# A change to a kernel

A Trainium2 kernel in raw Bass. Each change is traced through the code before it is run; then its result is given, and at the end why.

## The inputs

From the reference program:

~~~python
D_MODEL = 2048
BATCH = 1
SEQ = 256
DEPTH = 1
N_META = 16
NORM_EPS = 1e-6
L2_EPS = 1e-6
GDN_HEADS = 8
GDN_DK = 128
GDN_DV = 128
GDN_CONV = 4
GDN_CHUNK = 64
MLA_HEADS = 8
MLA_Q_LORA = 768
MLA_KV_LORA = 512
MLA_D_NOPE = 128
MLA_D_ROPE = 64
MLA_DV = 128
ROPE_THETA = 10000.0
ATTN_BLOCK = 128
RWKV_HEADS = 16
RWKV_N = 64
RWKV_W = RWKV_HEADS * RWKV_N
RWKV_DECAY_LORA = 64
RWKV_A_LORA = 64
RWKV_G_LORA = 160
RWKV_LN_EPS = 64e-5
RWKV_IN = 3 * RWKV_W + RWKV_DECAY_LORA + RWKV_A_LORA + RWKV_G_LORA
N_BRANCH = 3
BRANCH_W = 1024
N_GROUPS = 4
EXPERTS_PER_GROUP = 8
N_EXPERTS = N_GROUPS * EXPERTS_PER_GROUP
TOP_K = 2
D_EXPERT = 512
MOE_BLOCK = 128
GDN_QK = GDN_HEADS * GDN_DK
GDN_VW = GDN_HEADS * GDN_DV
IN_SPLITS = (GDN_QK, GDN_QK, GDN_VW, GDN_VW, GDN_HEADS, GDN_HEADS,
             MLA_Q_LORA, MLA_KV_LORA, MLA_D_ROPE, RWKV_IN, N_BRANCH * D_MODEL)
D_IN = sum(IN_SPLITS)
kernel_name = 'hybrid_gdn_mla_rwkv7_hmoe'
F32 = jnp.float32
~~~

The reference program's inputs, by name, type and shape:

~~~text
x: float32 [1, 256, 2048]
meta_tokens: float32 [16, 2048]
norm_mix: float32 [1, 2048]
w_in: float32 [1, 2048, 14960]
gdn_conv: float32 [1, 4, 3072]
gdn_a_log: float32 [1, 8]
gdn_dt_bias: float32 [1, 8]
gdn_norm: float32 [1, 128]
mla_q_norm: float32 [1, 768]
mla_w_q_up: float32 [1, 768, 1536]
mla_kv_norm: float32 [1, 512]
mla_w_kv_up: float32 [1, 512, 2048]
rwkv_mu: float32 [1, 3360]
rwkv_w0: float32 [1, 1024]
rwkv_w2: float32 [1, 64, 1024]
rwkv_a0: float32 [1, 1024]
rwkv_a2: float32 [1, 64, 1024]
rwkv_g2: float32 [1, 160, 1024]
rwkv_k_k: float32 [1, 1024]
rwkv_k_a: float32 [1, 1024]
rwkv_r_k: float32 [1, 16, 64]
rwkv_ln_w: float32 [1, 1024]
rwkv_ln_b: float32 [1, 1024]
w_branch: float32 [1, 3, 1024, 2048]
w_out: float32 [1, 2048, 2048]
norm_ffn: float32 [1, 2048]
w_router_group: float32 [1, 2048, 4]
b_router_group: float32 [1, 4]
w_router_expert: float32 [1, 2048, 32]
b_router_expert: float32 [1, 32]
w_exp_gate: float32 [1, 32, 2048, 512]
w_exp_up: float32 [1, 32, 2048, 512]
w_exp_down: float32 [1, 32, 512, 2048]
norm_final: float32 [2048]
~~~

## The kernel

This version passes the check below. Parts that the changes do not touch are left out, as marked.

~~~python
from contextlib import ExitStack
import numpy as np
import concourse.bass as bass
from concourse import mybir
ALU = mybir.AluOpType
ACT = mybir.ActivationFunctionType
AX = mybir.AxisListType
F32 = mybir.dt.float32
I32 = mybir.dt.int32
U32 = mybir.dt.uint32
ds = bass.ds
D, SEQ, META = 2048, 256, 16
T = SEQ + META
PAD = 16
TP = T + PAD
C = 32
NC = TP // C
KT = D // 128
GH = 8
GQ = GH // 4
RH = 16
RQ = RH // 4
QL, KVL, ROPE, MH = 768, 512, 64, 8
BR = 1024
EPS = 1e-6
RLN_EPS = 64e-5
NE, NG, EPG, DE = 32, 4, 8, 512
CAP = 64
# ... lines 29 to 36 left out
    def __init__(self, widths):
        self.at, self.width, n = {}, {}, 0
        for name, w in widths:
            self.at[name], self.width[name] = n, w
            n += w
        self.n = n
PAR = Columns([("norm_mix", 16), ("conv", 96), ("alog", 2), ("dtb", 2), ("gdn_norm", 1), ("qnorm", 6),
               ("kvnorm", 4), ("mu", 24), ("mu_wa", 1), ("mu_g1", 1), ("mu_g2", 1), ("w0", 8), ("a0", 8),
               ("k_k", 8), ("k_a", 8), ("r_k", 8), ("ln_w", 8), ("ln_b", 8)])
CON = Columns([("ident", 128), ("bd_le", 128), ("bd_gt", 128), ("bd_one", 128), ("ones", 128),
# ... lines 47 to 49 left out
def constants():
# ... lines 51 to 53 left out
    def put(name, a):
        a = np.asarray(a, np.float32).reshape(len(a), -1)
        out[:len(a), CON.at[name]:CON.at[name] + CON.width[name]] = a
# ... lines 57 to 85 left out
    put("scan", np.tile((np.arange(TP) % C != 0)[None], (128, 1)))
    put("iota8", np.tile(np.arange(8)[None], (128, 1)))
    put("iota32", np.tile(np.arange(32)[None], (128, 1)))
    put("slot", np.tile((p % CAP)[None], (128, 1)))
# ... lines 90 to 92 left out
    def put(name, a):
        out[:a.shape[0], PAR.at[name]:PAR.at[name] + PAR.width[name]] = a
    def cols(a):
        return np.ascontiguousarray(a.reshape(-1, 128).T)
# ... lines 97 to 112 left out
N_SMALL, N_QKV, N_QUP, N_KVUP, N_Z, N_RKV, N_LORA = 0, 15, 39, 47, 51, 59, 83
N_MERGE = 86
N_OUT = N_MERGE + 72
M_SMALL, M_QKV, M_QUP, M_KVUP, M_Z, M_RKV, M_LORA = 0, 15, 39, 55, 75, 83, 107
M_MERGE = 131
M_OUT = M_MERGE + 96
# ... lines 119 to 133 left out
BRANCHES = (1, 0, 2)
def program(nc, x, meta, par, con, w_in, w_q_up, w_kv_up, w2, a2, g2, w_branch, w_out,
            norm_ffn, norm_final, w_rg, w_re, b_rg, b_re, e_gate, e_up, e_down, out):
    nc_dram = {}
    def dram(name, shape, dt=F32):
        return nc.dram_tensor(name, shape, dt, kind="Internal").ap()
# ... lines 140 to 143 left out
    with ExitStack() as ctx:
        def sem(name):
            return ctx.enter_context(nc.semaphore(name))
        arena = ctx.enter_context(nc.sbuf_tensor("arena", [128, 53200], F32))
        psum = [ctx.enter_context(nc.psum_tensor(f"bank{i}", [128, 512], F32)) for i in range(8)]
        place = [0]
        def view(at, *shape):
            n = int(np.prod(shape))
            a = arena[:, at:at + n]
            if len(shape) == 2:
                a = a.rearrange("p (a b) -> p a b", a=shape[0])
            if len(shape) == 3:
                a = a.rearrange("p (a b c) -> p a b c", a=shape[0], b=shape[1])
            if len(shape) == 4:
                a = a.rearrange("p (a b c d) -> p a b c d", a=shape[0], b=shape[1], c=shape[2])
            return a
        def new(*shape):
            at = place[0]
            place[0] += int(np.prod(shape))
            assert place[0] <= 53200, place[0]
            return view(at, *shape)
        CONST = new(CON.n)
        PARAM = new(PAR.n)
        def con_(name, rows=128):
            return CONST[0:rows, CON.at[name]:CON.at[name] + CON.width[name]]
        def par_(name, j=0, rows=128):
            return PARAM[0:rows, PAR.at[name] + j:PAR.at[name] + j + 1]
        ident = con_("ident")
        stats = new(400)
        A_RING = place[0]
        ring = new(4, 2048)
        HT = new(KT, T)
        A_Y = place[0]
        Y = new(3, 8, SEQ)
        A_MG = place[0]
        MG = new(KT, SEQ)
        W0 = place[0]
        Z = ZR = new(8, SEQ)
        CV = new(24, TP)
        AT = new(NC, GQ, C)
        AM = new(NC, GQ, C)
        TT = new(NC, GQ, C)
        DT = new(NC * GQ, C)
        DA = new(NC * GQ, C)
        S = new(8, 128)
        KD = new(2, GQ, 128)
        VB = new(2, GQ, 128)
        R = new(GQ, 128)
        VN = new(GQ, 128)
        O1 = new(GQ, 128)
        GU = view(A_MG + 3072, NC * GQ, C)
        BT = new(NC, 4)
        GS_ = new(8, NC * GQ)
        GL = new(NC * GQ, 4)
        A_SQ = place[0]
        SQ = new(2, TP)
        RN = new(2, TP)
        GM = view(A_SQ, NC * GQ, 4)
        A_RAW = place[0]
        RAW = new(24, TP)
        A_TAIL = place[0]
        CQKV = new(10, T)
        KPE = new(T)
        LR = new(3, TP)
        BA = new(TP)
        KN = view(A_RAW, 8, T)
        VT = view(A_RAW + 8 * T, 3, 1024)
        QN = view(A_Y + 2 * 8 * SEQ, 8, SEQ)
        QPE = view(A_MG, 8, SEQ)
        A_MT = A_MG + 8 * SEQ
        SS = view(A_MT, 2, T)
        PX = view(A_MT + 2 * T, 2, T)
        PT = view(A_MT + 4 * T, 2, 384)
        IA = view(A_MG, 1024)
        IU = view(A_MG + 1024, 1024)
        IT = view(A_MG + 2048, 1024)
        GU2 = view(A_MG + 2048, NC * GQ, C)
        O = view(A_MG, 8, GQ, 128)
# ... lines 222 to 229 left out
        pdone = sem("products_done")
        pev = sem("products_evacuated")
        s_csq = sem("latent_squared")
        s_csqf = sem("latent_square_read")
        s_crt = sem("latent_rooted")
        s_cn = sem("latent_normed")
        s_lr = sem("lora_mixed")
        s_conv = sem("conv_done")
# ... lines 238 to 240 left out
        a_pt, a_pc, a_o, a_oc = sem("probs_turned"), sem("probs_copied"), sem("heads_out"), sem("heads_kept")
        XT = view(W0, 2, D)
        XM = view(W0 + 2 * D, D)
        XJ = view(W0 + 3 * D, D)
# ... lines 245 to 252 left out
        k_su, k_s, k_o1, k_oo = sem("state_increments"), sem("state_updated"), sem("state_outputs"), sem("chunk_outputs")
        k_n, k_nr, k_t, k_y = sem("o_squares"), sem("o_roots"), sem("o_normed"), sem("o_turned")
        k_yd = sem("gdn_output")
        raw_free = sem("raw_pads_zeroed_again")
        SCQ = 128.0 ** -0.5
        INC = ((2, 0), (3, 0), (6, 256), (7, 256))
        QK = CV.rearrange("p (a h) t -> p a h t", a=3)
        def grow(j):
            return GS_[:, j, :]
# ... lines 262 to 271 left out
            for h in range(4):
                pool.dma_start(TT.rearrange("p c q s -> p (c q) s")[32 * h:32 * h + 32],
                             gdn_u.rearrange("(h c) (s t) -> h s c t", h=4, s=C)[h]).then_inc(d_ul, 16)
        def rkv_block(pe, j):
            in_block(pe, N_RKV + j, M_RKV + j)
        def rkv_evac(act, j):
            evac(act, M_RKV + j, RAW[:, j, PAD:TP])
        def pe_gdn(pe):
            pe.wait_ge(a_oc, 16)
            pe.wait_ge(a_pc, 16)
            for c in range(NC):
# ... lines 283 to 289 left out
            pe.matmul(psum[6][:, 96:114], con_("bd_one"), g, start=True, stop=True)
            pe.matmul(psum[6][:, 128:200], con_("ones"), GM.rearrange("p a b -> p (a b)"), start=True, stop=True).then_inc(b_p, 1)
            GUf = GU.rearrange("p a b -> p (a b)")
            for a in range(2):
# ... lines 294 to 300 left out
            for i in range(16):
# ... lines 302 to 304 left out
                if i >= 2:
                    pe.wait_ge(l_rt, i - 1)
                pe.matmul(psum[4 + i % 2][:, 0:TP], con_("ones"), SQ[:, i % 2, :], start=True, stop=True).then_inc(l_ss, 1)
                if i % 4 == 3:
                    rkv_block(pe, i // 4)
# ... lines 310 to 315 left out
                                   QK[:, 1, h, C * c:C * c + C], QK[:, 0:2, h, C * c:C * c + C],
                                   start=True, stop=True, tile_position=(0, 32 * (h % 4)))
                mm.then_inc(g_a, 1)
            for j in range(4, 13):
                rkv_block(pe, j)
            def tokens(c):
                if c:
                    pe.wait_ge(k_tc, c)
                for a in range(2):
                    for h in range(8):
                        at = 256 * a + 128 * (h // 4)
                        mm = pe.matmul(psum[4][32 * (h % 4):32 * (h % 4) + 32, at:at + 128], QK[:, 1 + a, h, C * c:C * c + C],
                                       ident, start=True, stop=True, tile_position=(0, 32 * (h % 4)))
                mm.then_inc(k_tok, 1)
# ... lines 330 to 332 left out
            for c in range(NC):
# ... lines 334 to 366 left out
                        mm = pe.matmul(psum[7][p, at:at + 128], AT[p, c, h // 4, :], VN[p, h // 4, :], start=True, stop=True,
                                       tile_position=(32 * (h % 4), 32 * (h % 4)))
                    mm.then_inc(k_t, 1)
                rkv_block(pe, 13 + c)
            rkv_block(pe, 22)
            rkv_block(pe, 23)
            pe.wait_ge(k_n, 3)
            for g in range(4):
                if g >= 2:
# ... lines 376 to 379 left out
        def act_gdn(act):
            act.wait_ge(s_conv, 24)
            act.activation(Z, ZR, ACT.Silu)
            for a in range(3):
# ... lines 384 to 408 left out
            for i in range(17):
                if i < 16:
                    if i >= 2:
                        act.wait_ge(l_ss, i - 1)
                    act.activation(SQ[:, i % 2, :], CV[:, i, :], ACT.Square).then_inc(l_sq, 1)
                if i:
                    act.wait_ge(l_ss, i)
                    if i > 2:
                        act.wait_ge(l_n, i - 2)
                    act.activation(RN[:, (i - 1) % 2, :], psum[4 + (i - 1) % 2][:, 0:TP], ACT.Sqrt, bias=con_("eps")).then_inc(l_rt, 1)
                    if i % 4 == 0:
                        act.wait_ge(raw_free, 1)
                        rkv_evac(act, i // 4 - 1)
            for j in range(4, 13):
                rkv_evac(act, j)
            def keep(c):
                act.wait_ge(k_tok, c + 1)
                if c >= 2:
                    act.wait_ge(k_su, c - 1)
                    act.wait_ge(k_r, c - 1)
                for q in range(GQ):
                    act.activation(KD[:, c % 2, q, :], psum[4][:, 128 * q:128 * q + 128], ACT.Copy,
                                   scale=grow(3)[:, 2 * c + q:2 * c + q + 1])
                    act.activation(VB[:, c % 2, q, :], psum[4][:, 256 + 128 * q:384 + 128 * q], ACT.Copy,
                                   scale=grow(0)[:, 2 * c + q:2 * c + q + 1])
                act.drain().then_inc(k_tc, 1)
            keep(0)
            for c in range(NC):
# ... lines 437 to 442 left out
                if c:
                    if c > 1:
                        act.wait_ge(k_oo, c - 1)
                    for q in range(GQ):
                        act.activation(O1[:, q, :], psum[5][:, 256 + 128 * q:384 + 128 * q], ACT.Copy,
                                       scale=grow(5)[:, 2 * c + q:2 * c + q + 1])
                    act.drain().then_inc(k_o1, 1)
                if c + 1 < NC:
                    keep(c + 1)
                rkv_evac(act, 13 + c)
            rkv_evac(act, 22)
            rkv_evac(act, 23)
            act.wait_ge(k_n, 1)
            act.activation(stats[:, 40:56], stats[:, 24:40], ACT.Sqrt, scale=1.0 / 128, bias=con_("eps")).then_inc(k_nr, 1)
        def invert(v, A, U, tmp, z):
            for t in range(1, C):
                a = A[:, :, t, 0:t].unsqueeze(2).broadcast_to([72, z, t, t])
                w = tmp[:, 0:z * t * t].rearrange("p (z s k) -> p z s k", z=z, s=t)
                if z == 1:
                    v.tensor_tensor(w[:, 0], U[:, 0, 0:t, 0:t], a[:, 0], ALU.mult)
                else:
                    for y in range(z):
                        v.tensor_tensor(w[:, y], U[:, y, 0:t, 0:t], a[:, y], ALU.mult)
                v.drain()
                for y in range(z):
                    v.tensor_reduce(U[:, y, 0:t, t:t + 1], w[:, y], AX.X, ALU.add)
                v.drain()
        def unit(v, U, z):
            v.memset(U, 0.0)
            v.drain()
            v.memset(U.rearrange("p (z a) -> p z a", z=z)[:, :, 0:C * C:C + 1], 1.0)
            v.drain()
        def v_gdn(v):
            v.wait_ge(a_oc, 16)
            v.memset(RAW[:, :, 0:PAD], 0.0).then_inc(raw_free, 1)
            v.wait_ge(b_t, 1)
            v.tensor_copy(BT.rearrange("p a b -> p (a b)"), psum[6][:, 0:36])
            v.drain()
# ... lines 481 to 508 left out
            for i in range(16):
                v.wait_ge(l_rt, i + 1)
                v.reciprocal(RN[:, i % 2, :], RN[:, i % 2, :])
                v.drain()
                v.tensor_tensor(CV[:, i, :], CV[:, i, :], RN[:, i % 2, :], ALU.mult).then_inc(l_n, 1)
            unit(v, IU[0:72], 1)
            for c in range(NC):
# ... lines 516 to 570 left out
        CW = float(np.exp(-0.5))
        XR = view(W0, 3, 8, TP)
        XR24 = view(W0, 24, TP)
        SG = view(W0 + 24 * TP, 8, TP)
        CS = view(W0 + 32 * TP, 8, TP)
        RA = view(W0 + 40 * TP, 8, TP)
        RG = view(W0 + 48 * TP, 8, SEQ)
        PC = view(W0 + 48 * TP + 8 * SEQ, 8, NC)
        assert W0 + 48 * TP + 8 * SEQ + 8 * NC <= A_RAW
        T1, T2, T3 = (view(A_RAW + 8 * TP * i, 8, TP) for i in range(3))
        BON = Y[:, 2]
        BPR = view(W0 + 32 * TP, 8, SEQ)
        GB = view(A_TAIL, 2, SEQ)
        BB = view(A_TAIL + 512, 2, SEQ)
        IT2 = view(A_TAIL + 1024, 2 * 31 * 31)
        YO = view(A_TAIL + 1024, NC - 1, RQ, 64)
# ... lines 587 to 589 left out
        SR = view(A_RAW + 1152, RQ, 64)
        SK = view(A_RAW + 1408, RQ, 64)
        RS = view(A_RAW + 1664, 8, 64)
        BK = view(A_RAW + 8 * TP, 2, RQ, 2, 64)
        VV = view(A_RAW + 8 * TP + 1024, 2, RQ, 64)
        YD = view(W0 + 16 * TP, 32, 64)
        YT = view(A_RAW + 8 * TP, 8, SEQ)
        RK = arena[:, W0:W0 + 48 * TP].rearrange("p (a h t) -> p a h t", a=2, h=24)[:, :, 0:8, :]
# ... lines 598 to 609 left out
        mg_in, mg_done = sem("merge_inputs"), sem("merged")
        xh, h2s = sem("residual_loaded"), sem("residual_added")
        U_SUMS, U_EXPS, U_PREP, U_CHAIN = 4, 7, 10, 20
        FILL = [U_CHAIN + 2 * c if c < 3 else U_CHAIN + 3 + c for c in range(NC)]
        FILL2 = [U_CHAIN + 2 * c + 1 if c < 3 else None for c in range(NC)]
        def half(h):
            return slice(64 * (h % 2), 64 * (h % 2) + 64)
        def quad(h):
            return slice(32 * (h % 4), 32 * (h % 4) + 32)
        def sp_rest(sp, load):
# ... lines 620 to 623 left out
            win = w_in.rearrange("(k p) n -> p k n", p=128)
            def merge_loads(turn, s):
                b = BRANCHES[turn]
                wb = w_branch[b].rearrange("(k p) n -> p k n", p=128)
                for pair in range(4):
                    n = N_MERGE + 24 * turn + 12 * s + 3 * pair
                    at = BR * s + 256 * pair
                    load_w(n, wb[:, :, at:at + 256], 8, 256)
                    for j in range(2):
                        load_w(n + 1 + j, win[:, :, IN0_GATE + D * b + at + 128 * j:IN0_GATE + D * b + at + 128 * (j + 1)], 16, 128)
            def load_w(n, src, k, width):
                load(n, src, ring[:, n % 4, :].rearrange("p (k n) -> p k n", k=k))
# ... lines 636 to 641 left out
        def pe_rest(pe):
# ... lines 643 to 688 left out
            def tokens(c):
                if c:
                    pe.wait_ge(r_tk, c)
                    pe.wait_ge(r_st, c)
                t = slice(C * c, C * c + C)
                for h in range(RH):
                    i, q = h // 2, h // 4
                    for j, src in enumerate((T3[half(h), i, t], XR[half(h), 1, i, t], XR[half(h), 2, i, t])):
                        b, at = (psum[4], 128 * q + 64 * j) if j < 2 else (psum[5], 64 * q)
                        mm = pe.matmul(b[quad(h), at:at + 64], src, ident[half(h), half(h)], start=True, stop=True,
                                       tile_position=(64 * (h % 2), 32 * (h % 4)))
                mm.then_inc(r_tok, 1)
# ... lines 701 to 749 left out
                    mm.then_inc(r_yp, 1)
                if c + 1 < NC:
                    tokens(c + 1)
            pe.wait_ge(r_yn, 1)
            for g in range(2):
                for c in range(4 * g, 4 * g + 4):
                    for h in range(RH):
                        mm = pe.matmul(psum[4 + 2 * g + (h % 4) // 2][half(h), 128 * (c % 4) + 32 * (h // 4):128 * (c % 4) + 32 * (h // 4) + 32],
                                       YD[quad(h), 4 * c + h // 4, :], ident[quad(h), quad(h)], start=True, stop=True,
                                       tile_position=(32 * (h % 4), 64 * (h % 2)))
                mm.then_inc(r_yt, 1)
            pe.wait_ge(r_y, 1)
            pe.sem_inc(e_used, 2)
            for u in range(32, 48):
                merge_block(pe, u)
            pe.wait_ge(mg_done, 48)
            pe.sem_inc(e_used, 1)
            def turn_sum(p):
                pe.wait_ge(f_pn, p + 1)
                if p >= 2:
                    pe.wait_ge(f_tc, p - 1)
                for k in range(2):
                    for a in range(2):
                        mm = pe.transpose(psum[4 + p % 2][:, 256 * k + 128 * a:256 * k + 128 * a + 128],
                                          HN[:, a, 256 * p + 128 * k:256 * p + 128 * k + 128], ident)
                mm.then_inc(f_t, 1)
            def logits(p):
                pe.wait_ge(f_tc, p + 1)
                for a in range(2):
                    for k in range(2):
                        mm = pe.matmul(psum[6 + a][:, 0:36], HNT[:, p % 2, k, 128 * a:128 * (a + 1)], WR[:, 2 * p + k, :],
                                       start=p == 0 and k == 0, stop=p == 7 and k == 1)
                mm.then_inc(f_lg, 1)
# ... lines 783 to 807 left out
        def weights1(eng, n):
            eng.wait_ge(wld[n % 4], 16 * (n // 4 + 1) + (16 if n % 4 == N_LORA % 4 else 0))
        def merge_block(pe, u):
            turn, blk = divmod(u, 16)
            b = BRANCHES[turn]
            pair, j = divmod(blk, 2)
            n = N_MERGE + 24 * turn + 3 * pair
            m = M_MERGE + 2 * u
            weights1(pe, n + 1 + j)
            wg = ring[:, (n + 1 + j) % 4, :].rearrange("p (k n) -> p k n", k=KT)
            dense(pe, m, [(128, SEQ, wg[:, k, :], HT[:, k, META:T], k == 0, k == KT - 1) for k in range(KT)])
            weights1(pe, n)
            wb = ring[:, n % 4, :].rearrange("p (k n) -> p k n", k=8)
            dense(pe, m + 1, [(128, SEQ, wb[:, k, 128 * j:128 * (j + 1)], Y[:, b, k, :], k == 0, k == 7) for k in range(8)])
        def merge_evac(act, u):
            m = M_MERGE + 2 * u
            if u >= 2:
                act.wait_ge(mg_done, u - 1)
            evac(act, m, GB[:, u % 2, :], ACT.Sigmoid, cols=SEQ)
            evac(act, m + 1, BB[:, u % 2, :], cols=SEQ)
        def out_load(act, p):
            n = N_OUT + 2 * p
            act.wait_ge(pdone, uses_with(n - 3))
            for a in range(2):
                act.dma_start(ring[:, (n + a) % 4, :].rearrange("p (k n) -> p k n", k=8),
                              w_out.rearrange("(k p) n -> p k n", p=128)[:, 8 * a:8 * a + 8, 256 * p:256 * (p + 1)]
                              ).then_inc(wld[(n + a) % 4], 16)
        def act_rest(act):
            act.wait_ge(s_lr, 1)
            act.activation(LR[0:64, 0, PAD:TP], LR[0:64, 0, PAD:TP], ACT.Tanh)
            act.activation(LR[:, 1, PAD:TP], LR[:, 1, PAD:TP], ACT.Sigmoid)
# ... lines 839 to 851 left out
            for i in range(8):
                act.wait_ge(r_kss, i + 1)
                act.activation(T3[:, i, :], psum[4 + i % 2][:, 0:TP], ACT.Sqrt, bias=con_("eps")).then_inc(r_krt, 1)
            for u in range(U_SUMS, U_EXPS):
                merge_evac(act, u)
# ... lines 857 to 864 left out
            def keep(c):
                act.wait_ge(r_tok, c + 1)
                if c == 0:
                    act.wait_ge(q_uw, 16)
                if c >= 2:
                    act.wait_ge(r_up, c - 1)
                    act.wait_ge(r_yp, c - 2) if c > 2 else None
                act.activation(BK[:, c % 2], psum[4][:, :].rearrange("p (q a n) -> p q a n", q=4, a=2), ACT.Copy)
                act.activation(VV[:, c % 2], psum[5][:, 0:256].rearrange("p (q n) -> p q n", q=4), ACT.Copy)
                act.drain().then_inc(r_tk, 1)
            keep(0)
            for c in range(NC):
# ... lines 877 to 885 left out
                if FILL2[c] is not None:
                    merge_evac(act, FILL2[c])
                if c:
                    act.wait_ge(r_yp, c)
                    act.activation(YO[:, c - 1].rearrange("p a b -> p (a b)"), psum[2][:, 0:256], ACT.Copy).then_inc(r_yo, 1)
                if c + 1 < NC:
                    keep(c + 1)
            act.wait_ge(r_v1, 1)
            act.activation(stats[:, 96:128], stats[:, 96:128], ACT.Sqrt, scale=1.0 / 64, bias=con_("rln_eps")).then_inc(r_v2, 1)
            for u in range(32, 48):
                merge_evac(act, u)
                if u == 32:
                    act.wait_ge(r_y, 1)
# ... lines 899 to 921 left out
        def bc(name, n, j=0):
            at = PAR.at[name] + j
            return PARAM[:, at:at + 8].unsqueeze(2).broadcast_to([128, 8, n])
# ... lines 925 to 1068 left out
        HN = view(A_RING + 8192 + 4096, 2, D)
        HNT = view(A_RING + 8192 + 8192, 2, 2, SEQ)
        FN = view(W0, D)
        WR = view(W0 + D, KT, 36)
        RB = stats[:, 200:236]
        A_RS = A_RING + 6912
        LG = view(A_RS + 36, 2, 36)
# ... lines 1076 to 1079 left out
        GH_ = view(A_RS + 164, 2, 4)
        E8 = view(A_RS + 172, 2, 8)
        O01 = view(A_RS + 188, 2, 2, NE)
        OS = view(A_RS + 316, 2, NE)
        RKM = view(A_RS + 380, 2, NE + 2)
        WTE = view(A_RS + 448, 2, NE)
        W1 = view(A_RS + 512, 2, NE)
        WT = view(A_RS + 652, 2, 2)
        RC = view(A_RS + 656, 8)
        RI = view(A_RS + 664, 4).bitcast(I32)
        SEL = view(A_RS + 680, 2, 2, CAP)
        SELW = view(A_RS + 936, 2, 128)
        GE = view(A_RS + 1192, 2, NG, EPG)
        assert A_RS + 1192 + 64 <= A_RING + 8192
        SELT = view(A_RING + 8192 + 8192, 2, 2 * 128)
        XG = view(A_RING + 5888, 1024)
        YS = view(A_RING + 4864, 1024)
        XGT = view(A_RING, 2, 8, 128)
        SL = view(A_RING + 2048, 256)
        AA = view(A_RING + 2304, 256)
        ATT = view(A_RING + 2560, 2, 128)
        A_E = 53200 - 4 * 8192
        ering = view(A_E, 4, 8192)
        NF = view(A_RING + 2816, D)
        OUT = view(A_E + 8192, 2, D)
        OJ = view(A_E + 8192 + 4096, 2, D)
# ... lines 1106 to 1120 left out
        AHEAD = 2
        def rounds(eng):
            eng.wait_ge(f_rd, 1)
            return eng.value_load(RI[0:1, 0:1], min_val=1, max_val=SEQ // CAP)
# ... lines 1125 to 1150 left out
        def pe_moe(pe):
# ... lines 1152 to 1157 left out
            pe.matmul(psum[5][:, 64:96], con_("ones"), OS[:, 0], start=True, stop=False)
            pe.matmul(psum[5][:, 64:96], con_("ones"), OS[:, 1], start=False, stop=True).then_inc(f_rk, 1)
            pe.sem_inc(x_tt, 1)
            pe.wait_ge(f_hn, 1)
            def gather(r, n, buf):
                at = r * (NE + 1) + n
                pe.wait_ge(x_sel, r * (NE + AHEAD) + n + 1)
                if not (isinstance(r, int) and isinstance(n, int)):
                    pe.wait_ge(x_gt, at)
                for q in range(2):
                    for a in range(2):
                        for m in range(2):
                            mm = pe.matmul(psum[q][64 * m:64 * m + 64, :], SEL[:, buf, a, :], HN[:, a, 1024 * m + 512 * q:1024 * m + 512 * (q + 1)],
                                           start=a == 0, stop=a == 1, tile_position=(0, 64 * m), skip_group_check=True)
                mm.then_inc(x_gp, 1)
            def turn(r, n):
                pe.wait_ge(x_gk, r * (NE + 1) + n + 1)
                for j in range(8):
                    mm = pe.transpose(psum[j // 4][:, 128 * (j % 4):128 * (j % 4) + 128], XG[:, j:1024:8], ident)
                mm.then_inc(x_t, 1)
            def combine(at, k, buf):
                a, q = divmod(k, 2)
                if k == 0:
                    pe.wait_ge(x_y1, at + 1)
                    pe.wait_ge(x_y2, at + 1)
                    pe.wait_ge(x_st, at + 1)
                pe.wait_ge(x_cd, at * 4 + (k + 1))
                for m in range(2):
                    mm = pe.matmul(psum[3 + 3 * m][:, :], SELT[64 * m:64 * m + 64, buf, 128 * a:128 * a + 128],
                                   YS[64 * m:64 * m + 64, 512 * q:512 * (q + 1)], start=True, stop=True, tile_position=(64 * m, 0))
                mm.then_inc(x_c, 1)
# ... lines 1189 to 1239 left out
        def act_moe(act):
            act.wait_ge(f_sr, 1)
            act.activation(stats[:, 132:134], stats[:, 130:132], ACT.Sqrt, scale=1.0 / D, bias=con_("eps")).then_inc(f_rt, 1)
            act.wait_ge(f_rc, 1)
            act.wait_ge(f_t, 8)
# ... lines 1245 to 1255 left out
            def keep(r, n, buf):
                at = r * (NE + 1) + n
                act.wait_ge(x_gp, at + 1)
                if not (isinstance(r, int) and isinstance(n, int)):
                    act.wait_ge(x_t, at)
                for a in range(2):
                    act.activation(XG[:, 512 * a:512 * (a + 1)], psum[a][:, :], ACT.Copy)
                act.drain().then_inc(x_gk, 1)
                act.wait_ge(x_t, at + 1)
                act.wait_ge(e_used, (r * NE + n) * 3 + 1)
                for a in range(2):
                    act.activation(XGT[:, buf, 4 * a:4 * a + 4, :].rearrange("p a b -> p (a b)"), psum[a][:, :], ACT.Copy)
                act.drain().then_inc(x_gt, 1)
# ... lines 1269 to 1287 left out
            for a in range(2):
                act.wait_ge(z_sm, a + 1)
                act.activation(OJ[:, a, :], H2[:, a, :], ACT.Square, accum_out=stats[:, 140 + a:141 + a])
                act.drain()
                act.activation(stats[:, 142 + a:143 + a], stats[:, 140 + a:141 + a], ACT.Sqrt, scale=1.0 / D, bias=con_("eps")).then_inc(z_rt, 1)
        def v_moe(v):
            v.memset(G8, -3e38)
# ... lines 1295 to 1375 left out
            def select(r, n, buf):
                if not isinstance(n, int):
                    v.wait_ge(x_gp, r * (NE + 1) + (n - 1))
                elif not isinstance(r, int):
                    v.wait_ge(x_gp, r * (NE + 1))
                for a in range(2):
                    rank = RKM[:, a, n:n + 1] if isinstance(n, int) else RKM[:, a, ds(n, 1)]
                    v.tensor_scalar(SEL[:, buf, a, :], con_("slot")[:, 0:CAP], rank, None, ALU.is_equal)
                v.drain().then_inc(x_sel, 1)
            def add(at, k):
                a, q = divmod(k, 2)
                v.wait_ge(x_c, at * 4 + (k + 1))
                for m in range(2):
                    h = H2[:, a, 1024 * m + 512 * q:1024 * m + 512 * (q + 1)]
                    mm = v.tensor_tensor(h, h, psum[3 + 3 * m][:, :], ALU.add)
                v.drain().then_inc(x_cd, 1)
# ... lines 1392 to 1432 left out
        STOP = program.stop
        @block.sync
        def _(sp):
# ... lines 1436 to 1439 left out
            win = w_in.rearrange("(k p) n -> p k n", p=128)
            def load(n, src, dst=None, turn=0, need=None):
                if n >= 4:
                    sp.wait_ge(pdone, (uses_with(n - 4) if need is None else need) + 4 * turn)
                sp.dma_start(ring[:, n % 4, :].rearrange("p (k n) -> p k n", k=src.shape[1]) if dst is None else dst,
                             src).then_inc(wld[n % 4], 16)
            def win_block(n, at, width):
                load(n, win[:, :, at:at + width], ring[:, n % 4, 0:KT * width].rearrange("p (k n) -> p k n", k=KT))
# ... lines 1448 to 1477 left out
            sp_rest(sp, load)
        def dense(pe, m, products, turn=0):
            if m >= 2:
                pe.wait_ge(pev, m - 1 + 4 * turn)
            for rows, cols, lhs, rhs, first, last in products:
                mm = pe.matmul(psum[m % 2][0:rows, 0:cols], lhs, rhs, start=first, stop=last)
            mm.then_inc(pdone, 1)
            return mm
        def weights(eng, n, turn=0):
            eng.wait_ge(wld[n % 4], 16 * (n // 4 + 1) + 16 * turn)
        def in_block(pe, n, m, width=128, lo=0, turn=0):
            weights(pe, n, turn)
            w = ring[:, n % 4, 0:KT * width].rearrange("p (k n) -> p k n", k=KT)
            dense(pe, m, [(width, T - lo, w[:, k, :], HT[:, k, lo:T], k == 0, k == KT - 1) for k in range(KT)],
                  turn)
        @block.tensor
        def _(pe):
# ... lines 1495 to 1504 left out
            pe.wait_ge(ht_ready, KT)
            for n in range(15):
                in_block(pe, n, n, {0: 16, 11: 64, 14: 32}.get(n, 128))
            with pe.Fori(0, 3) as i:
                for j in range(8):
                    in_block(pe, N_QKV + j, M_QKV + j, turn=2 * i)
            for i in range(10):
                pe.wait_ge(s_csq, i + 1)
                b = psum[6 if i < 6 else 7]
                pe.matmul(b[:, 0:T], con_("ones"), SQ[:, i % 2, 0:T], start=i in (0, 6), stop=i in (5, 9)).then_inc(s_csqf, 1)
            pe.wait_ge(s_cn, 10)
            for h in range(8):
                n, m = N_QUP + h, M_QUP + 2 * h
                weights(pe, n)
                w = ring[:, n % 4, 0:6 * 192].rearrange("p (k n) -> p k n", k=6)
                dense(pe, m, [(128, SEQ, w[:, k, 0:128], CQKV[:, k, META:T], k == 0, k == 5) for k in range(6)])
                dense(pe, m + 1, [(64, SEQ, w[:, k, 128:192], CQKV[:, k, META:T], k == 0, k == 5)
                                  for k in range(6)])
            for j in range(4):
# ... lines 1524 to 1531 left out
            for i in range(5):
                pe.wait_ge(pev, M_QUP + 4 * i + 4 if i < 4 else M_SMALL + 12)
                if i >= 2:
                    pe.wait_ge(s_rotd, i - 1)
# ... lines 1536 to 1540 left out
            for i in range(17):
# ... lines 1542 to 1552 left out
                if i >= 1:
# ... lines 1554 to 1562 left out
                    if i_ >= 1:
                        pe.wait_ge(a_oc, i_)
                    pe.matmul(psum[7][:, 0:128], VT[0:META, 0, 128 * h:128 * (h + 1)], PT[0:META, i_ % 2, 256:384],
                              start=True, stop=False)
# ... lines 1567 to 1575 left out
            pe_rest(pe)
        def evac(act, m, dst, func=ACT.Copy, rows=128, cols=T, turn=0, **kw):
            act.wait_ge(pdone, m + 1 + 4 * turn)
            act.activation(dst, psum[m % 2][0:rows, 0:cols], func, **kw).then_inc(pev, 1)
        @block.scalar
        def _(act):
# ... lines 1582 to 1586 left out
            act.drain()
            act.activation(XJ[0:META, :], XM[0:META, :], ACT.Square, accum_out=stats[0:META, 2:3]).then_inc(sq0, 1)
            act.drain()
            act.activation(stats[:, 4:7], stats[:, 0:3], ACT.Sqrt, scale=1.0 / D, bias=con_("eps")).then_inc(rt0, 1)
            for k in range(KT):
                act.wait_ge(ht_t, k + 1)
                act.activation(HT[:, k, :], psum[4 + k % 4][:, 0:T], ACT.Copy, scale=par_("norm_mix", k)).then_inc(ht_ready, 1)
            act.wait_ge(zeroed, 2)
            for n in range(15):
                dst = {0: BA[0:16, PAD:TP], 11: KPE[0:64], 12: LR[:, 0, PAD:TP], 13: LR[:, 1, PAD:TP],
                       14: LR[0:32, 2, PAD:TP]}.get(n, CQKV[:, max(n - 1, 0) % 10, :])
                evac(act, n, dst, rows={0: 16, 11: 64, 14: 32}.get(n, 128))
            act.drain()
            for i in range(10):
                if i >= 2:
                    act.wait_ge(s_csqf, i - 1)
                act.activation(SQ[:, i % 2, 0:T], CQKV[:, i, :], ACT.Square).then_inc(s_csq, 1)
                if i == 1:
                    with act.Fori(0, 3) as r:
                        for j in range(8):
                            evac(act, M_QKV + j, RAW[:, ds(r * 8 + j, 1), PAD:TP], turn=2 * r)
            act.wait_ge(s_csqf, 10)
            act.activation(RN[:, 0, 0:T], psum[6][:, 0:T], ACT.Sqrt, scale=1.0 / QL, bias=con_("eps")).then_inc(s_crt, 1)
            act.activation(RN[:, 1, 0:T], psum[7][:, 0:T], ACT.Sqrt, scale=1.0 / KVL, bias=con_("eps")).then_inc(s_crt, 1)
            for h in range(8):
                evac(act, M_QUP + 2 * h, QN[:, h, :], cols=SEQ)
                evac(act, M_QUP + 2 * h + 1, QPE[0:64, h, :], rows=64, cols=SEQ)
            act.wait_ge(s_conv, 24)
            for j in range(4):
                m = M_KVUP + 5 * j
                for a in range(2):
                    evac(act, m + a, KN[:, 2 * j + a, :])
                for a in range(3):
                    r = META if a == 0 else 128
                    evac(act, m + 2 + a, VT[0:r, a, 256 * j:256 * (j + 1)], rows=r, cols=256)
            for i in range(17):
                if i < 16:
# ... lines 1624 to 1631 left out
                if i >= 1:
# ... lines 1633 to 1640 left out
                    act.wait_ge(a_o, i_ + 1)
                    act.activation(Y[:, 1, h, 128 * a:128 * (a + 1)], psum[7][:, 0:128], ACT.Copy).then_inc(a_oc, 1)
            if STOP == "mla":
                return
# ... lines 1645 to 1649 left out
        def _(v):
# ... lines 1651 to 1660 left out
            v.memset(CV[:, :, 0:PAD], 0.0)
            v.memset(RAW[:, :, 0:PAD], 0.0)
            v.drain().then_inc(zeroed, 1)
            v.wait_ge(pev, 15)
            LD = view(A_MG, 3, TP)
            for j, mu in enumerate(("mu_wa", "mu_g1", "mu_g2")):
                r = 32 if j == 2 else 128
                v.tensor_tensor(LD[0:r, j, PAD:TP], LR[0:r, j, PAD - 1:TP - 1], LR[0:r, j, PAD:TP], ALU.subtract)
            v.drain()
            for j, mu in enumerate(("mu_wa", "mu_g1", "mu_g2")):
                r = 32 if j == 2 else 128
                v.scalar_tensor_tensor(LR[0:r, j, PAD:TP], LD[0:r, j, PAD:TP], par_(mu, 0, r), LR[0:r, j, PAD:TP], ALU.mult, ALU.add)
            v.drain().then_inc(s_lr, 1)
            v.wait_ge(s_crt, 2)
            for a in range(2):
                v.reciprocal(RN[:, a, 0:T], RN[:, a, 0:T])
            v.drain()
            for i in range(10):
                g = par_("qnorm", i) if i < 6 else par_("kvnorm", i - 6)
                v.scalar_tensor_tensor(CQKV[:, i, :], CQKV[:, i, :], g, RN[:, int(i >= 6), 0:T], ALU.mult, ALU.mult).then_inc(s_cn, 1)
            v.wait_ge(pev, M_QUP)
            with v.Fori(0, 24) as i:
                def tap(j):
                    return PARAM[:, ds(i + (PAR.at["conv"] + 24 * j), 1)]
                dst = CV[:, ds(i, 1), PAD:TP]
                v.tensor_scalar(dst, RAW[:, ds(i, 1), PAD - 3:TP - 3], tap(0), None, ALU.mult)
                for j in range(1, 4):
                    v.drain()
                    mm = v.scalar_tensor_tensor(dst, RAW[:, ds(i, 1), PAD - 3 + j:TP - 3 + j], tap(j), dst, ALU.mult, ALU.add)
                mm.then_inc(s_conv, 1)
            for i in range(5):
                v.wait_ge(s_rot, i + 1)
# ... lines 1693 to 1729 left out
        def _(pool):
            if STOP == "mla":
                return
            pool_gdn(pool)
            if STOP == "gdn":
                return
            pool_rest(pool)
program.stop = None
_INS = ["x", "meta", "par", "con", "w_in", "w_q_up", "w_kv_up", "w2", "a2", "g2", "w_branch", "w_out",
        "norm_ffn", "norm_final", "w_rg", "w_re", "b_rg", "b_re", "e_gate", "e_up", "e_down"]
def arrays_of(inputs):
    i = {k: np.ascontiguousarray(v) for k, v in inputs.items()}
    return {"x": i["x"][0], "meta": i["meta_tokens"], "par": per_channel(i), "con": constants(),
            "w_in": i["w_in"][0], "w_q_up": i["mla_w_q_up"][0], "w_kv_up": i["mla_w_kv_up"][0],
            "w2": i["rwkv_w2"][0], "a2": i["rwkv_a2"][0], "g2": i["rwkv_g2"][0],
            "w_branch": i["w_branch"][0], "w_out": i["w_out"][0],
            "norm_ffn": i["norm_ffn"], "norm_final": i["norm_final"][None],
            "w_rg": i["w_router_group"][0], "w_re": i["w_router_expert"][0],
            "b_rg": i["b_router_group"], "b_re": i["b_router_expert"],
            "e_gate": i["w_exp_gate"][0], "e_up": i["w_exp_up"][0], "e_down": i["w_exp_down"][0]}
def kernel(**inputs):
# ... lines 1751 to 1755 left out
    for name in _INS:
        a = np.ascontiguousarray(given[name])
        arrays[f"in_{name}"] = a
        args.append(nc.dram_tensor(f"in_{name}", a.shape, mybir.dt.from_np(a.dtype), kind="ExternalInput").ap())
    args.append(nc.dram_tensor("out_y", (SEQ, D), F32, kind="ExternalOutput").ap())
# ... lines 1761 to 1764 left out
~~~

## The check

Each version is built for the chip and then run in the instruction-level simulator with its race detector on. The run must end, and the outputs must be finite and agree with the reference within bounds. A version can fail by a data race, a semaphore race, a deadlock, NaN or inf, wrong values, a read of memory that it has not written, or a refusal by the build. The simulator fills memory that was never written with NaN and refuses most reads of bytes that still belong to an earlier tile.

## Change 1, to the kernel above

~~~diff
--- before.py
+++ after.py
@@ -206,14 +206,16 @@
         KPE = new(T)
         LR = new(3, TP)
         BA = new(TP)
-        KN = view(A_RAW, 8, T)
-        VT = view(A_RAW + 8 * T, 3, 1024)
+        KN = view(W0 + 8 * SEQ + 24 * TP, 8, T)
+        VT = view(W0 + 8 * SEQ + 24 * TP + 8 * T, 3, 1024)
+        assert W0 + 8 * SEQ + 24 * TP + 8 * T + 3 * 1024 <= A_SQ
         QN = view(A_Y + 2 * 8 * SEQ, 8, SEQ)
         QPE = view(A_MG, 8, SEQ)
         A_MT = A_MG + 8 * SEQ
         SS = view(A_MT, 2, T)
         PX = view(A_MT + 2 * T, 2, T)
         PT = view(A_MT + 4 * T, 2, 384)
+        SQL = view(W0 + 8 * SEQ + 24 * TP, 10, T)
         IA = view(A_MG, 1024)
         IU = view(A_MG + 1024, 1024)
         IT = view(A_MG + 2048, 1024)
@@ -253,7 +255,6 @@
         k_su, k_s, k_o1, k_oo = sem("state_increments"), sem("state_updated"), sem("state_outputs"), sem("chunk_outputs")
         k_n, k_nr, k_t, k_y = sem("o_squares"), sem("o_roots"), sem("o_normed"), sem("o_turned")
         k_yd = sem("gdn_output")
-        raw_free = sem("raw_pads_zeroed_again")
         SCQ = 128.0 ** -0.5
         INC = ((2, 0), (3, 0), (6, 256), (7, 256))
         QK = CV.rearrange("p (a h) t -> p a h t", a=3)
@@ -272,6 +273,7 @@
             for h in range(4):
                 pool.dma_start(TT.rearrange("p c q s -> p (c q) s")[32 * h:32 * h + 32],
                              gdn_u.rearrange("(h c) (s t) -> h s c t", h=4, s=C)[h]).then_inc(d_ul, 16)
+        RKV_PREP = 8
         def rkv_block(pe, j):
             in_block(pe, N_RKV + j, M_RKV + j)
         def rkv_evac(act, j):
@@ -316,7 +318,7 @@
                                    QK[:, 1, h, C * c:C * c + C], QK[:, 0:2, h, C * c:C * c + C],
                                    start=True, stop=True, tile_position=(0, 32 * (h % 4)))
                 mm.then_inc(g_a, 1)
-            for j in range(4, 13):
+            for j in range(4, 4 + RKV_PREP):
                 rkv_block(pe, j)
             def tokens(c):
                 if c:
@@ -367,9 +369,9 @@
                         mm = pe.matmul(psum[7][p, at:at + 128], AT[p, c, h // 4, :], VN[p, h // 4, :], start=True, stop=True,
                                        tile_position=(32 * (h % 4), 32 * (h % 4)))
                     mm.then_inc(k_t, 1)
-                rkv_block(pe, 13 + c)
-            rkv_block(pe, 22)
-            rkv_block(pe, 23)
+                rkv_block(pe, 4 + RKV_PREP + c)
+            for j in range(4 + RKV_PREP + NC, 24):
+                rkv_block(pe, j)
             pe.wait_ge(k_n, 3)
             for g in range(4):
                 if g >= 2:
@@ -417,9 +419,8 @@
                         act.wait_ge(l_n, i - 2)
                     act.activation(RN[:, (i - 1) % 2, :], psum[4 + (i - 1) % 2][:, 0:TP], ACT.Sqrt, bias=con_("eps")).then_inc(l_rt, 1)
                     if i % 4 == 0:
-                        act.wait_ge(raw_free, 1)
                         rkv_evac(act, i // 4 - 1)
-            for j in range(4, 13):
+            for j in range(4, 4 + RKV_PREP):
                 rkv_evac(act, j)
             def keep(c):
                 act.wait_ge(k_tok, c + 1)
@@ -449,11 +450,11 @@
                     act.drain().then_inc(k_o1, 1)
                 if c + 1 < NC:
                     keep(c + 1)
-                rkv_evac(act, 13 + c)
-            rkv_evac(act, 22)
-            rkv_evac(act, 23)
+                rkv_evac(act, 4 + RKV_PREP + c)
             act.wait_ge(k_n, 1)
             act.activation(stats[:, 40:56], stats[:, 24:40], ACT.Sqrt, scale=1.0 / 128, bias=con_("eps")).then_inc(k_nr, 1)
+            for j in range(4 + RKV_PREP + NC, 24):
+                rkv_evac(act, j)
         def invert(v, A, U, tmp, z):
             for t in range(1, C):
                 a = A[:, :, t, 0:t].unsqueeze(2).broadcast_to([72, z, t, t])
@@ -473,8 +474,6 @@
             v.memset(U.rearrange("p (z a) -> p z a", z=z)[:, :, 0:C * C:C + 1], 1.0)
             v.drain()
         def v_gdn(v):
-            v.wait_ge(a_oc, 16)
-            v.memset(RAW[:, :, 0:PAD], 0.0).then_inc(raw_free, 1)
             v.wait_ge(b_t, 1)
             v.tensor_copy(BT.rearrange("p a b -> p (a b)"), psum[6][:, 0:36])
             v.drain()
@@ -610,8 +609,10 @@
         mg_in, mg_done = sem("merge_inputs"), sem("merged")
         xh, h2s = sem("residual_loaded"), sem("residual_added")
         U_SUMS, U_EXPS, U_PREP, U_CHAIN = 4, 7, 10, 20
-        FILL = [U_CHAIN + 2 * c if c < 3 else U_CHAIN + 3 + c for c in range(NC)]
-        FILL2 = [U_CHAIN + 2 * c + 1 if c < 3 else None for c in range(NC)]
+        TWICE_FROM = 8
+        FILL = [U_CHAIN + c if c < TWICE_FROM else U_CHAIN + 2 * c - TWICE_FROM for c in range(NC)]
+        FILL2 = [U_CHAIN + 2 * c + 1 - TWICE_FROM if c >= TWICE_FROM else None for c in range(NC)]
+        U_END = U_CHAIN + 2 * NC - TWICE_FROM
         def half(h):
             return slice(64 * (h % 2), 64 * (h % 2) + 64)
         def quad(h):
@@ -750,6 +751,8 @@
                     mm.then_inc(r_yp, 1)
                 if c + 1 < NC:
                     tokens(c + 1)
+            if U_END < 32:
+                merge_block(pe, U_END)
             pe.wait_ge(r_yn, 1)
             for g in range(2):
                 for c in range(4 * g, 4 * g + 4):
@@ -758,6 +761,8 @@
                                        YD[quad(h), 4 * c + h // 4, :], ident[quad(h), quad(h)], start=True, stop=True,
                                        tile_position=(32 * (h % 4), 64 * (h % 2)))
                 mm.then_inc(r_yt, 1)
+            for u in range(U_END + 1, 32):
+                merge_block(pe, u)
             pe.wait_ge(r_y, 1)
             pe.sem_inc(e_used, 2)
             for u in range(32, 48):
@@ -892,7 +897,7 @@
                     keep(c + 1)
             act.wait_ge(r_v1, 1)
             act.activation(stats[:, 96:128], stats[:, 96:128], ACT.Sqrt, scale=1.0 / 64, bias=con_("rln_eps")).then_inc(r_v2, 1)
-            for u in range(32, 48):
+            for u in range(U_END, 48):
                 merge_evac(act, u)
                 if u == 32:
                     act.wait_ge(r_y, 1)
@@ -1505,13 +1510,14 @@
             pe.wait_ge(ht_ready, KT)
             for n in range(15):
                 in_block(pe, n, n, {0: 16, 11: 64, 14: 32}.get(n, 128))
+                if n == 12:
+                    for i in range(10):
+                        pe.wait_ge(s_csq, i + 1)
+                        mm = pe.matmul(psum[6 if i < 6 else 7][:, 0:T], con_("ones"), SQL[:, i, :], start=i in (0, 6), stop=i in (5, 9))
+                    mm.then_inc(s_csqf, 1)
             with pe.Fori(0, 3) as i:
                 for j in range(8):
                     in_block(pe, N_QKV + j, M_QKV + j, turn=2 * i)
-            for i in range(10):
-                pe.wait_ge(s_csq, i + 1)
-                b = psum[6 if i < 6 else 7]
-                pe.matmul(b[:, 0:T], con_("ones"), SQ[:, i % 2, 0:T], start=i in (0, 6), stop=i in (5, 9)).then_inc(s_csqf, 1)
             pe.wait_ge(s_cn, 10)
             for h in range(8):
                 n, m = N_QUP + h, M_QUP + 2 * h
@@ -1596,22 +1602,21 @@
                 dst = {0: BA[0:16, PAD:TP], 11: KPE[0:64], 12: LR[:, 0, PAD:TP], 13: LR[:, 1, PAD:TP],
                        14: LR[0:32, 2, PAD:TP]}.get(n, CQKV[:, max(n - 1, 0) % 10, :])
                 evac(act, n, dst, rows={0: 16, 11: 64, 14: 32}.get(n, 128))
-            act.drain()
-            for i in range(10):
-                if i >= 2:
-                    act.wait_ge(s_csqf, i - 1)
-                act.activation(SQ[:, i % 2, 0:T], CQKV[:, i, :], ACT.Square).then_inc(s_csq, 1)
-                if i == 1:
-                    with act.Fori(0, 3) as r:
-                        for j in range(8):
-                            evac(act, M_QKV + j, RAW[:, ds(r * 8 + j, 1), PAD:TP], turn=2 * r)
-            act.wait_ge(s_csqf, 10)
-            act.activation(RN[:, 0, 0:T], psum[6][:, 0:T], ACT.Sqrt, scale=1.0 / QL, bias=con_("eps")).then_inc(s_crt, 1)
-            act.activation(RN[:, 1, 0:T], psum[7][:, 0:T], ACT.Sqrt, scale=1.0 / KVL, bias=con_("eps")).then_inc(s_crt, 1)
+                if 2 <= n < 12:
+                    act.activation(SQL[:, n - 2, :], CQKV[:, n - 2, :], ACT.Square).then_inc(s_csq, 1)
+                if n < 11:
+                    act.drain()
+                if n == 12:
+                    act.wait_ge(s_csqf, 1)
+                    act.activation(RN[:, 0, 0:T], psum[6][:, 0:T], ACT.Sqrt, scale=1.0 / QL, bias=con_("eps")).then_inc(s_crt, 1)
+                    act.activation(RN[:, 1, 0:T], psum[7][:, 0:T], ACT.Sqrt, scale=1.0 / KVL, bias=con_("eps")).then_inc(s_crt, 1)
+            with act.Fori(0, 3) as r:
+                for j in range(8):
+                    evac(act, M_QKV + j, RAW[:, ds(r * 8 + j, 1), PAD:TP], turn=2 * r)
+            act.wait_ge(s_lr, 1)
             for h in range(8):
                 evac(act, M_QUP + 2 * h, QN[:, h, :], cols=SEQ)
                 evac(act, M_QUP + 2 * h + 1, QPE[0:64, h, :], rows=64, cols=SEQ)
-            act.wait_ge(s_conv, 24)
             for j in range(4):
                 m = M_KVUP + 5 * j
                 for a in range(2):
@@ -1661,6 +1666,13 @@
             v.memset(CV[:, :, 0:PAD], 0.0)
             v.memset(RAW[:, :, 0:PAD], 0.0)
             v.drain().then_inc(zeroed, 1)
+            v.wait_ge(s_crt, 2)
+            for a in range(2):
+                v.reciprocal(RN[:, a, 0:T], RN[:, a, 0:T])
+            v.drain()
+            for i in range(10):
+                g = par_("qnorm", i) if i < 6 else par_("kvnorm", i - 6)
+                v.scalar_tensor_tensor(CQKV[:, i, :], CQKV[:, i, :], g, RN[:, int(i >= 6), 0:T], ALU.mult, ALU.mult).then_inc(s_cn, 1)
             v.wait_ge(pev, 15)
             LD = view(A_MG, 3, TP)
             for j, mu in enumerate(("mu_wa", "mu_g1", "mu_g2")):
@@ -1671,13 +1683,6 @@
                 r = 32 if j == 2 else 128
                 v.scalar_tensor_tensor(LR[0:r, j, PAD:TP], LD[0:r, j, PAD:TP], par_(mu, 0, r), LR[0:r, j, PAD:TP], ALU.mult, ALU.add)
             v.drain().then_inc(s_lr, 1)
-            v.wait_ge(s_crt, 2)
-            for a in range(2):
-                v.reciprocal(RN[:, a, 0:T], RN[:, a, 0:T])
-            v.drain()
-            for i in range(10):
-                g = par_("qnorm", i) if i < 6 else par_("kvnorm", i - 6)
-                v.scalar_tensor_tensor(CQKV[:, i, :], CQKV[:, i, :], g, RN[:, int(i >= 6), 0:T], ALU.mult, ALU.mult).then_inc(s_cn, 1)
             v.wait_ge(pev, M_QUP)
             with v.Fori(0, 24) as i:
                 def tap(j):
~~~

### Trace

1. The diff, in order.
   - KN and VT move from A_RAW to W0+8960, with an assert against A_SQ; SQL (10 by T) is added at the same base.
   - `raw_free` goes, along with its pad memset, V's `a_oc` wait and ACT's wait.
   - RKV_PREP=8 re-deals rkv blocks 4..23, and ACT's k_nr root moves ahead of the last evacuations.
   - FILL, FILL2 and U_END re-deal merge units 20..31, with tails on PE and ACT.
   - Latent squares, sums and roots move into the 15-block input loop (SQL, banks 6 and 7, s_csq, s_csqf, s_crt).
   - ACT gains a wait on s_lr and loses its s_conv wait before the kv-up evacuations.
   - V normalises CQKV before the LoRA mix.

2. Space. From W0: Z 2048 and CV 24*288=6912 give 8960. Then AT, AM, TT, DT and DA take 5*576=2880, S 1024, KD 512, VB 512, R, VN and O1 256 each, BT 36, GS_ 144, GL 72: 5948 in all, ending at A_SQ. KN 2176 plus VT 3072 is 5248, so the assert holds. KN/VT cover AT through VB and 64 columns of R, and stop before BT. SQL takes 2720, over KN and the first 544 columns of VT. XT, XM and XJ end at W0+8192, below SQL. Nothing new is allocated.

3. Squares. The destination is `CQKV[:, max(n - 1, 0) % 10, :]`: n=1 fills 0, n=2 fills 1, n=10 fills 9. The added `SQL[:, n - 2, :]` square at n=2 reads CQKV 0, written in trip 1 and followed by that trip's `act.drain()`. At n=6 it reads 4, drained at n=5. At n=11 it reads 9, drained at n=10. Ten squares give s_csq=10. The same-engine read-after-write hazard is closed on every trip by the drain.

4. Could the new PE wait deadlock? After block 12, PE waits s_csq 1..10. Block 12 itself needed pev>=11, the evacuation of n=10. ACT reaches the n=11 square once pdone is 12, which PE has already issued. The sums run, and the last one raises s_csqf to 1; the Trainium skill says matmuls complete in program order, so one increment covers all ten. ACT at n=12 evacuates on pdone 13, then waits s_csqf 1. PE's block 13 needs pev>=12 and block 14 needs pev>=13, both already given by n=11 and n=12. No cycle.

5. Banks 6 and 7 earlier held HT transposes (`psum[4 + k % 4]`). PE passed `ht_ready` 16, so ACT's reads are over. Starts are at i=0 and i=6, stops at 5 and 9, one group per bank. ACT reads both after s_csqf. Later PE use of those banks follows pev waits that ACT satisfies after the roots.

6. V now normalises first. s_crt=2 follows all squares through s_csqf, so the in-place write of CQKV cannot meet an ACT read. RN is reciprocated, drained, then used. Each s_cn increment is on an instruction, and PE waits for 10 before q-up. V's pev 15 wait comes later, and ACT does not need V to reach it.

7. Does LD at A_MG (864 columns) now race QPE at the same address? Formerly s_cn came after s_lr and ordered them. Now PE may run q-up while V still mixes. The added `act.wait_ge(s_lr, 1)` stands before the first QPE evacuation, and s_lr is on a drain. V needs only pev 15, given beforehand. Ordered.

8. The removed s_conv wait protected RAW from KN/VT writes while the conv read it. KN/VT now lie at W0+8960; the conv writes CV below that and reads RAW. `act_gdn` still opens with `act.wait_ge(s_conv, 24)`, before any rkv_evac into RAW. The SQL bytes under KN were last read by PE before s_csqf, which ACT waited for. Ordered.

9. RAW pads. V zeroes `RAW[:, :, 0:PAD]` at the start. Conv evacuations and rkv evacuations write only PAD:TP, and KN/VT no longer lie there. The pads stay zero, so dropping the second memset is sound.

10. Can a GDN write hit KN/VT while attention reads them? V lost `wait_ge(a_oc, 16)`, but its first instruction is `v.wait_ge(b_t, 1)`. PE raises b_t inside pe_gdn, after its own a_oc 16 wait. The head product reads VT before a_o and a_oc, so all attention reads precede AT, DT and DA writes by V. ACT passed a_o 16 before act_gdn. Pool's printed TT load takes gdn_u; the opening of pool_gdn is left out.

11. Rkv schedule. Blocks 4..11, then 12+c for c=0..8 gives 12..20, then 21, 22, 23. ACT matches the sequence. Block 12+c (m=95+c) needs the evacuation of 10+c, the same two-trip lag as 13+c against 11+c before. For c=0 that is 10, in the prep list; c=4 needs 14; c=8 needs 18. All 24 are covered.

12. Does ACT's k_nr before evacuations 21..23 lock? PE's block 23 (m=106) needs pev 105, the evacuation of 21, which now follows k_n 1. The printed name for k_n is "o_squares"; the final chunk's products (k_t) are issued before block 21, so V's first square has its inputs. V's lines are left out. PE then waits k_n 3 after block 23, and ACT has given k_nr by then. No cycle appears in printed lines.

13. Merge. FILL is 20..27 for c=0..7 and 28 at c=8; FILL2 is 29 at c=8 only. U_END=20+18-8=30. PE runs 30 after the chain, 31 after the r_yt transposes, then 32..47; ACT evacuates 30..47 in order. Every unit occurs once.

14. Tail order. PE's unit 30 needs u=29 evacuated in c=8, which ACT does in its loop. ACT then waits r_v1, gives r_v2 and evacuates 30. PE waits r_yn, transposes into banks 4..7, and runs 31 in banks 0 and 1 after 30 has been evacuated. Then it waits r_y. ACT's r_y wait stays after u=32's evacuation, and that product needs PE past r_y: consistent. The consumer raising mg_done is in left-out lines; whether it takes units in plain order is not shown.

15. Does `pe.sem_inc(e_used, 2)`, which may fire before unit 31's reads finish, release Y[:,0]? The arena bound gives W0+27116<=53200, so W0<=26084 and A_E=20432>=W0-5652. Y[:,0] ends at W0-8192, below every expert slot. HT and ring are lower still. Closed.

16. Weighing. The riskiest new access is KN/VT over the GDN scratch, closed by `v.wait_ge(b_t, 1)` behind PE's a_oc wait; next is QPE over LD, closed by the s_lr wait. The remaining doubt is the unseen merge consumer. The forecast is a pass.

Verdict before the run: it passes the check (chance of passing: 80 in 100).

### Result

The version passed the check.

## Why change 1 passed

A near version failed with a data race:

~~~text
RaceCondition: Single-core race (core 0)
WRITE(arena) without proper synchronization with prior op READ(arena) which is DVE instruction #25, but this WRITE is only synchronized with DVE instructions through #21.
Prior Instruction I-9648 : DVE TensorScalarPtr out=[dt.float32@arena_set+51804:[[53200, 128], [1, 272]]] in=[dt.float32@arena_set+21744:[[53200, 128], [1, 272]], dt.float32@arena_set+2581:[[53200, 128], [1, 1]], dt.float32@arena_set+51804:[[53200, 128], [1, 272]]] op0=AluOpType.mult reverse0=False op1=AluOpType.add reverse1=False apply_transpose=False is_tensor_scalar_addr=False is_scalar_tensor_tensor=True is_tensor_tensor_scan=False negate_second_output=False 
[cut]
~~~

From that version to this one:

~~~diff
--- before.py
+++ after.py
@@ -1614,4 +1614,5 @@
                 for j in range(8):
                     evac(act, M_QKV + j, RAW[:, ds(r * 8 + j, 1), PAD:TP], turn=2 * r)
+            act.wait_ge(s_lr, 1)
             for h in range(8):
                 evac(act, M_QUP + 2 * h, QN[:, h, :], cols=SEQ)
~~~

The easiest break was `LD = view(A_MG, 3, TP)` against `QPE = view(A_MG, 8, SEQ)`, which start at the same column. The change puts V's CQKV normalisation ahead of the LoRA mix. `s_cn` therefore no longer implies `s_lr`: PE may run the q-up products, and ACT could evacuate them into QPE, while V still reads LD. The added `act.wait_ge(s_lr, 1)` before that evacuation loop holds ACT until `v.drain().then_inc(s_lr, 1)`.

The near version differs only by lacking that wait. Its message names a DVE read at 21744 with scalar 2581 and output 51804. From the printed sizes, taking 2581 as `mu_wa` (column 151 of PARAM) puts A_MG at 21728. Then 21744 is `LD[:, 0, PAD:TP]`, and 51804 is `LR[:, 0, PAD:TP]`: the mix's first `scalar_tensor_tensor`.

The write is cut from the message. It is likely the first QPE evacuation, columns 21728 to 21983. Synchronisation only through DVE #21 fits the last `s_cn` increment, with three subtracts before #25 (likely; drains not counted).

The deciding rule comes from the code and the message: overlapping accesses on two engines, at least one of them a write, need a wait between them, and `s_cn` stopped being one.

The trace in hindsight. The forecast was right. Step 7 decided it: it named LD against QPE and the `s_lr` wait that the near version lacks.

Step 2 is false in "AT through VB and 64 columns of R". AT through VB is 4928 columns and KN plus VT is 5248, so the remaining 320 cover all 256 of R and 64 of VN. The end still lies before BT, so the finding stands.

Step 10 rests on an increment of `b_t` in left-out lines of pe_gdn, and leaves pool_gdn's opening unseen. Step 12 rests on V's unseen `k_n` lines, and step 14 leaves the merge consumer open. The pass settles these doubts for the simulator's run only; a chip was not run.

To carry over. When a block is moved ahead of another on one engine, list which later increments used to imply the block now behind it. Check that every other engine overwriting that block's scratch, as QPE does LD, now waits on its own semaphore or on a later one that still implies it.
